# A change to a kernel

A Trainium2 kernel in raw Bass. Each change is traced through the code before it is run; then its result is given, and at the end why.

## The inputs

From the reference program:

~~~python
D_MODEL = 1024
BATCH = 1
SEQ = 512
DEPTH = 1
CHUNK = 64
EPS = 1e-6
GMLP_BLOCK = 128
GMLP_GROUPS = 4
GMLP_GROUP_DIM = 128
GMLP_WIDTH = GMLP_GROUPS * GMLP_GROUP_DIM
HG_HEADS = 8
HG_DK = 128
HG_DV = D_MODEL // HG_HEADS
HG_WIDTH = HG_HEADS * HG_DK
HG_VWIDTH = HG_HEADS * HG_DV
N_BRANCH = 2
D_FF = 4 * D_MODEL
IN_SPLITS = (GMLP_WIDTH, GMLP_WIDTH, HG_WIDTH, HG_WIDTH, HG_VWIDTH, HG_VWIDTH, D_MODEL, D_MODEL)
IN_COLS = sum(IN_SPLITS)
DEPTH_2 = 2
N_EVEN = (DEPTH_2 + 1) // 2
N_ODD = DEPTH_2 // 2
D_FF_2 = 2816
N_MOD = 9
ATT_HEADS = 4
ATT_QK_DIM = 64
ATT_V_DIM = 2 * ATT_QK_DIM
QK_COLS = ATT_HEADS * 2 * ATT_QK_DIM
ATT_WIDTH = ATT_HEADS * ATT_V_DIM
Q_BLOCK = 128
POOL_WINDOWS = (2, 4, 8, 16)
POOL_GROUPS = len(POOL_WINDOWS)
POOL_WIDTH = D_MODEL // 2
POOL_GROUP_DIM = POOL_WIDTH // POOL_GROUPS
AB_IN_WIDTH = 2 * QK_COLS + ATT_WIDTH + POOL_WIDTH
MIX_WIDTH = ATT_WIDTH + POOL_WIDTH
CONV_WIDTH = D_MODEL
CONV_K = 3
_drawn_inputs = setup_inputs
def setup_inputs(seed=0):
    out = dict(first_inputs(seed))
    for name, value in second_inputs(seed + 1).items():
        if name != "x":
            out[name + "_2"] = value
    return out
def setup_inputs(seed=0):
    import zlib
    import numpy as np
    out = dict(_drawn_inputs(seed))
    spreads = {}
    factors = {'gmlp_ln_g': 2.988,
     'gmlp_ln_b': 7.623,
     'hg_norm_g': 2.676,
     'qk_norm_g_2': 8.0,
     'lambda_q1_2': 64.0,
     'lambda_k1_2': 200.0,
     'lambda_q2_2': 4.299,
     'lambda_k2_2': 2.82,
     'subln_g_2': 2.913}
    for name, (base, spread) in spreads.items():
        noise = np.random.default_rng([zlib.crc32(name.encode()), seed]).standard_normal(out[name].shape)
        drawn = base * np.exp(spread * noise) if base else spread * noise
        out[name] = __import__('jax').numpy.asarray(drawn.astype(out[name].dtype))
    for name, factor in factors.items():
        out[name] = (out[name] * factor).astype(out[name].dtype)
    return out
~~~

## The kernel

This version passes the check below. Parts that the changes do not touch are left out, as marked.

~~~python
from contextlib import ExitStack
import concourse.bass as bass
from concourse import mybir
F32 = mybir.dt.float32
F32R = mybir.dt.float32r
I32 = mybir.dt.int32
U8 = mybir.dt.uint8
ALU = mybir.AluOpType
ACT = mybir.ActivationFunctionType
AX = mybir.AxisListType
ds = bass.ds
P = 128
EPS = 1e-6
class Steps:
    def __init__(self, sem, names, reps=1, base=0):
        self.sem, self.names, self.base, self.per = sem, list(names), base, len(names)
        assert len(set(self.names)) == self.per
        self.end = base + reps * self.per
        self.place = {n: k for k, n in enumerate(self.names)}
        self.cursor = 0
    def one(self, name):
        assert self.names[self.cursor % self.per] == name, (name, self.names[self.cursor % self.per])
        self.cursor += 1
        return 1
    def after(self, name, i=0):
        k = self.base + self.place[name] + 1
        return k + i * self.per if isinstance(i, int) else i * self.per + k
    def before(self, i=0):
        return self.base + i * self.per if isinstance(i, int) else i * self.per + self.base
# ... lines 30 to 37 left out
):
    _, S, D = x.shape
    DK = D // P
    NT = S // P
    PAN = 2 * P
# ... lines 43 to 47 left out
    PAIRS = D // PAN
    QUADS = DK // 2
    HALVES = [64, 32, 16, 8, 4, 2, 1]
    LV = len(HALVES)
    LAST = LV - 1
# ... lines 53 to 85 left out
    with ctx:
        cursor = [(nc.sbuf_usable_end - nc.sbuf_bytes_remaining + 31) // 32 * 32]
        def sb(name, shape, dt, offset=None):
            size = {F32: 4, F32R: 4, I32: 4, U8: 1}[dt]
            for n in shape[1:]:
                size *= n
            if offset is None:
                offset = cursor[0]
                cursor[0] = (offset + size + 31) // 32 * 32
            return nc.alloc_sbuf_tensor_at(name, shape, dt, offset=offset)
        def sem(name):
            return ctx.enter_context(nc.semaphore(name))
        xT = sb("xT", [P, DK, S], F32)
        w_raw = sb("w_raw", [P, 2, UNIT], F32)
        w_hi = sb("w_hi", [P, 2, UNIT], F32R)
        w_lo = sb("w_lo", [P, 2, UNIT], F32R)
        a_hi = sb("a_hi", [P, DK, S], F32R)
        a_lo = sb("a_lo", [P, DK, S], F32R)
        KB = 1024
        arena = cursor[0]
        cursor[0] += 82 * KB
# ... lines 107 to 112 stand in the diff
        ones = sb("ones", [P, P], F32)
        half_ones = sb("half_ones", [P, P], F32)
        ident = sb("ident", [P, P], F32)
        causal = sb("causal", [P, P], F32)
        cols = sb("cols", [P, 112], F32)
        mod = sb("mod", [P, 2, MODS], F32)
        b_cols = sb("b_cols", [P, 2, MODS], F32)
        mgain = sb("mgain", [P, 6, DK], F32)
        gate = sb("gate", [P, 6, DK], F32)
        zero8 = sb("zero8", [P, DK], F32)
        c_act = sb("c_act", [P, DK], F32)
        eps_col = sb("eps_col", [P, 1], F32)
        one_col = sb("one_col", [P, 1], F32)
        eps2_col = sb("eps2_col", [P, 1], F32)
        pair_gain = sb("pair_gain", [P, DK], F32)
        square_gain = sb("square_gain", [P, DK], F32)
        small = sb("small", [P, 64], F32)
        ident_r = sb("ident_r", [P, P], F32R, cursor[0])
        causal_r = sb("causal_r", [P, P], F32R, cursor[0] + 4 * P)
        sum_gain = sb("sum_gain", [P, 2, P], F32, cursor[0])
        level_mask = sb("level_mask", [P, LV + 1, P], U8)
        def ar(name, shape, dt, kb):
            return sb(name, shape, dt, arena + kb * KB)
# ... lines 136 to 154 left out
        zi = ar("zi", [P, NT, PAN], F32, 52)
        de = ar("de", [P, 2, 2 * S], F32, 56)
        ql = ar("ql", [P, 2, 2 * S], F32, 64)
        kl = ar("kl", [P, 2, 2 * S], F32, 72)
        def level_scores(v):
            if v >= LAST:
                both = pm[:, :, 0:2 * DIAG].rearrange("p b (t n) -> p b t n", n=DIAG)
                return both[:, :, :, 0:P] if v == LV else both[:, :, :, P:DIAG]
# ... lines 163 to 168 stand in the diff
            return buf[:, :, :].rearrange("p a n -> p (a n)")[:, 0:2 * 768].rearrange("p (h n) -> p h n", h=2)
        eq = per_head(de)
        sc = per_head(ql)
        kd = nt[:, :, 0:384]
        plain_ssq, plain_rstd = ev[:, 1, 0:S], ev[:, 1, S:2 * S]
        gm_in = nt
        gu = ar("gu", [P, GW // P, S], F32, 48)
        gv = ar("gv", [P, NT, GW], F32, 56)
# ... lines 177 to 196 left out
        pm = ctx.enter_context(nc.psum_tensor("pm", [P, 4, S], F32))
# ... lines 198 to 205 left out
        consts_ready = sem("consts_ready")
# ... lines 207 to 214 left out
        s_n_act, s_n_dve, s_n_pe = sem("norm_act"), sem("norm_dve"), sem("norm_pe")
        s_fin_dve = sem("final_norm_dve")
        s_tail_pe, s_tail_dve = sem("tail_half_pe"), sem("tail_half_dve")
        s_r_act, s_r_dve = sem("gates_act"), sem("gates_dve")
        s_h_act, s_h_dve, s_h_pe = sem("hg_act"), sem("hg_dve"), sem("hg_pe")
# ... lines 220 to 241 left out
        norm_act, norm_dve, norm_pe = {}, {}, {}
        ba = bd = bp = 0
        for name in NORMS:
# ... lines 245 to 256 left out
            if name in TAIL:
# ... lines 258 to 260 left out
                norm_act[name] = Steps(s_n_act, names, base=ba)
                ba = norm_act[name].end
                names = [f"add{k}" for k in range(DK - 1)] + [f"t{k}{half}" for half in "ab" for k in range(DK)]
                names += [f"lo{k}" for k in range(DK)]
                norm_dve[name] = Steps(s_n_dve, names, base=bd)
                bd = norm_dve[name].end
                norm_pe[name] = Steps(s_n_pe, ["suma", "sumb"], base=bp)
                bp = norm_pe[name].end
# ... lines 269 to 271 left out
            norm_act[name] = Steps(s_n_act, names, base=ba)
            ba = norm_act[name].end
            names = [f"add{k}" for k in range(DK - 2)] + ["t0"]
            for k in range(1, DK):
                names += [f"t{k}", f"lo{k - 1}"]
            names += [f"lo{DK - 1}"]
            norm_dve[name] = Steps(s_n_dve, names, base=bd)
            bd = norm_dve[name].end
            norm_pe[name] = Steps(s_n_pe, ["sum"] + (["plain_sum"] if name == "00" else []), base=bp)
# ... lines 281 to 299 stand in the diff
        gm_dve = Steps(s_g_dve, [f"bn{t}" for t in range(NT)] + [f"ag{t}" for t in range(NT)]
                       + [f"{n}{t}" for t in range(NT) for n in ("n", "g", "b")] + ["wz", "mb0", "mu0"]
                       + [f"{n}{g + (n != 'dl')}" for g in range(3) for n in ("mb", "mu", "dl")] + ["dl3"])
        gm_pe = Steps(s_g_pe, ["ws", "mix"])
        mix_act = Steps(s_m_act, ["mh"], reps=PAIRS)
        mix_dve = Steps(s_m_dve, ["m", "ml"], reps=PAIRS, base=1)
        ff_act = Steps(s_f_act, [f"hi{v}" for v in range(4)], reps=FFG)
        ff_dve = Steps(s_f_dve, [f"{n}{v}" for v in range(4) for n in ("hid", "lo")], reps=FFG, base=1)
        ada = Steps(s_ada, [f"a{k}" for k in range(DK)], reps=2 * FFG)
        asum = Steps(s_asum, ["tr", "rd"], reps=2 * FFG)
        mod_pe = Steps(s_mod_pe, ["mod"], reps=2 * FFG)
        mod_dve = Steps(s_mod, ["mod"], reps=2 * FFG)
# ... lines 312 to 315 left out
        for l in range(2):
            for j in range(2):
                for g, n in enumerate(GROUPS):
                    ffn_act[l, j, g] = Steps(s_w_act, ["hi"], reps=n // 2, base=ba)
                    ffn_dve[l, j, g] = Steps(s_w_dve, ["lo"], reps=n // 2, base=bd)
                    ba, bd = ffn_act[l, j, g].end, ffn_dve[l, j, g].end
# ... lines 322 to 358 left out
        names_d += ["rs22", "p22", "w22", "mx23", "qn3", "kn3", "rs23", "p23", "w23", "mx30", "mx31",
                    "rs30", "p30", "w30", "y2", "mx32", "rs31", "p31", "w31", "mx33", "rs32", "p32", "w32", "yl2",
# ... lines 361 to 371 left out
        cv_act = Steps(s_c_act, ["hi"], reps=PAIRS)
        cv_dve = Steps(s_c_dve, ["z"] + [f"{n}{it}{b}" for it in range(PAIRS) for n in ("y0", "y1", "y2", "lo")
                                         for b in range(2) if not (n == "lo" and b)])
        out_pe = Steps(s_o_pe, ["t0", "t1", "t2", "h0", "t3a", "t3b"])
        out_dve = Steps(s_o_dve, ["e0", "e1", "x6", "e2", "x7a", "x7b", "e3b"])
        C_MIX, C_FFN, C_FINAL, C_NG, C_CONV, C_PS, C_C, C_SUB, C_HG, C_QG = 0, 8, 16, 24, 72, 96, 100, 108, 109, 110
        def norm_cols(name):
            plain = {"mix": C_MIX, "ffn": C_FFN}
            if name in plain:
                return cols[:, plain[name]:plain[name] + DK], zero8[:, :]
            if name == "00":
# ... lines 383 to 389 stand in the diff
                  "11": U_FFN[1, 0, len(GROUPS) - 1] + GROUPS[-1], "12": U_CO}
        def taken(eng, un, banks=2):
            s = un % 2
            eng.wait_ge(out_taken[s], un - s + 2 + banks)
        def wait_x(eng, name, k):
            taken(eng, x_unit[name] + k // 2, k % 2 + 1)
        block = ctx.enter_context(nc.Block())
        @block.sync
        def _(sp):
# ... lines 399 to 411 left out
            for h, landed in enumerate((first_landed, raw_landed[0])):
                c = slice(h * DK // 2, (h + 1) * DK // 2)
# ... lines 414 to 486 left out
        def _(pool):
            pool.memset(ones[:, :], 1.0).then_inc(consts_ready, 1)
            pool.memset(half_ones[:, :], 0.0).then_inc(consts_ready, 1)
            pool.memset(ident[:, :], 0.0).then_inc(consts_ready, 1)
            pool.memset(causal[:, :], 0.0).then_inc(consts_ready, 1)
            pool.wait_ge(consts_ready, 4)
            pool.affine_select(out=ident[:, :], in_=ident[:, :], compare_op=ALU.not_equal, fill=1.0, base=0,
                               pattern=[[-1, P]], channel_multiplier=1).then_inc(consts_ready, 1)
            pool.affine_select(out=causal[:, :], in_=causal[:, :], compare_op=ALU.is_ge, fill=-1e30, base=0,
                               pattern=[[-1, P]], channel_multiplier=1).then_inc(consts_ready, 1)
            for h in range(2):
                pool.wait_ge(consts_ready, 6 + h)
                pool.memset(half_ones[64 * h:64 * h + 64, 64 * h:64 * h + 64], 1.0).then_inc(consts_ready, 1)
            pool.wait_ge(consts_ready, 8)
            pool.iota(xor_i[:, :], pattern=[[0, P]], base=0, channel_multiplier=1).then_inc(consts_ready, 1)
            pool.iota(col_i[:, :], pattern=[[1, P]], base=0, channel_multiplier=0).then_inc(consts_ready, 1)
            pool.iota(dif_i[:, :], pattern=[[1, P]], base=0, channel_multiplier=-1).then_inc(consts_ready, 1)
            pool.memset(zero8[:, :], 0.0).then_inc(consts_ready, 1)
            pool.memset(eps_col[:, :], EPS).then_inc(consts_ready, 1)
            pool.memset(one_col[:, :], 1.0).then_inc(consts_ready, 1)
            pool.memset(eps2_col[:, :], EPS * EPS).then_inc(consts_ready, 1)
            for h, half in enumerate("ab"):
                for j in (0, 2):
                    pool.wait_ge(s_n_act, norm_act["mix"].after(f"sq{j + 1}{half}"))
# ... lines 511 to 545 left out
        def _(pe):
# ... lines 547 to 606 left out
            def product_tail(slot, un, kc, hi, lo, name, wait_k=None):
                pe.wait_ge(lo_done, 2 * un + 1)
                pe.wait_ge(out_taken[slot], un + 2 - slot)
                for b, cols_ in ((0, slice(0, S)), (1, H[0]), (1, H[1])):
                    for k in range(kc):
# ... lines 612 to 621 left out
                        if cols_ is H[1] and k == kc // 2 - 1:
                            pe.wait_ge(norm_dve[name].sem, norm_dve[name].after(f"add{DK - 2}"))
# ... lines 624 to 632 left out
            def first_products(un, name):
# ... lines 634 to 650 left out
                def low_rows(ks):
                    for k in ks:
                        pe.wait_ge(norm_dve[name].sem, norm_dve[name].after(f"lo{k}"))
# ... lines 654 to 681 left out
            def norm_sum(name):
                pe.wait_ge(norm_dve[name].sem, norm_dve[name].after(f"add{DK - 3}"))
# ... lines 684 to 693 left out
            def normed(name):
                return lambda k: pe.wait_ge(norm_dve[name].sem, norm_dve[name].after(f"lo{k}"))
            def normed_hi(name):
                return lambda k: pe.wait_ge(s_n_act, norm_act[name].after(f"hi{k}"))
            pe.wait_ge(consts_ready, 15)
# ... lines 699 to 705 left out
            def first_sum_of(h):
# ... lines 707 to 711 left out
                mm.then_inc(s_n_pe, norm_pe["mix"].one(f"sum{'ab'[h]}"))
# ... lines 713 to 758 left out
            def pair(p, tokens):
# ... lines 760 to 765 left out
                for v in range(LAST):
                    pe.wait_ge(s_h_dve, hg_dve.after(f"K{v}", p))
                    if v >= 4:
                        pe.wait_ge(s_h_dve, hg_dve.after(f"cp{v - 4}", p))
# ... lines 770 to 775 left out
                pe.wait_ge(s_h_act, hg_act.after("qz", p))
                pe.wait_ge(s_h_dve, hg_dve.after(f"cp{LAST - 1}", p))
# ... lines 778 to 780 left out
                mm.then_inc(s_h_pe, hg_pe.one(f"s{LAST}"))
                ahead(AHEAD[LAST], AHEAD[LV])
                pe.wait_ge(s_h_dve, hg_dve.after("KD", p))
                for h in range(2):
                    for j in range(NT - 1):
# ... lines 786 to 788 left out
                        mm = pe.matmul(dst, kd[:, h, j * P:(j + 1) * P], eq[:, h, o:o + n], start=True, stop=True)
                    mm.then_inc(s_h_pe, hg_pe.one(f"x{h}"))
                ahead(AHEAD[LV], AHEAD[LV + 1])
                pe.wait_ge(s_h_act, hg_act.after("sc1", p))
                pe.wait_ge(out_taken[1], p * 4 + (U_HG + 6))
                for h in range(2):
                    for i in range(NT):
                        dst = pm[:, h, i * P:(i + 1) * P]
                        mm = pe.matmul(dst, zi[:, i, h * P:(h + 1) * P], st[:, h * NT + i, :],
                                       start=True, stop=(i == 0))
                        for j in range(i):
                            o = (0, 384, 640)[j] + (i - 1 - j) * P
                            mm = pe.matmul(dst, zi[:, j, h * P:(h + 1) * P], sc[:, h, o:o + P],
# ... lines 802 to 810 stand in the diff
                pair(p, (3,))
            pair(PAIRS - 1, (2, 3))
            product(0, U_MIX, DK, a_hi, a_lo)
            pe.wait_ge(gm_landed, 4 * 16)
            pe.wait_ge(s_h_dve, hg_dve.end)
            for g in range(4):
                mm = pe.transpose(pm[:, 0, g * P:(g + 1) * P], gm_in[:, 0, g * P:(g + 1) * P], ident[:, :])
            mm.then_inc(s_g_pe, gm_pe.one("ws"))
            product(1, U_MIX + 1, DK, c_hi, c_lo)
# ... lines 820 to 824 left out
            mm.then_inc(s_g_pe, gm_pe.one("mix"))
# ... lines 826 to 846 left out
            def modulation(q):
                pe.wait_ge(s_asum, asum.after("rd", q))
                pe.wait_ge(masks_ready, LV + 4 + 17)
# ... lines 850 to 965 left out
            def output_sum(h):
                pe.wait_ge(s_a_act, at_act.after(f"sqo{h}"))
# ... lines 968 to 1000 left out
            def mixed_step(j):
# ... lines 1002 to 1006 left out
                if b == 0:
                    pe.wait_ge(s_a_dve, at_dve.after(f"pl{k - 4}" if k >= 4 else f"yl{k}"))
# ... lines 1009 to 1029 left out
            def first_sum():
                pe.wait_ge(s_mod, mod_dve.end)
# ... lines 1032 to 1144 left out
        def _(act):
            def done(un):
                act.wait_ge(chunk_done, at(un, 2, 2))
            def weight_hi(un, halves=(0, 1), s=0):
                for h in halves:
# ... lines 1150 to 1154 left out
                    act.activation(w_hi[:, s, part], w_raw[:, s, part], ACT.Copy).then_inc(hi_done, 1)
# ... lines 1156 to 1256 left out
            def first_norm():
# ... lines 1258 to 1263 left out
                def log(half):
                    act.wait_ge(s_n_pe, norm_pe["mix"].after(f"sum{half}"))
# ... lines 1266 to 1272 left out
                def hi(k, half):
                    act.wait_ge(nd.sem, nd.after(f"t{k}{half}"))
                    c = H["ab".index(half)]
                    act.activation(a_hi[:, k, c], rows[k][:, c], ACT.Copy).then_inc(s_n_act, na.one(f"hi{k}{half}"))
                def first_weight_hi(h):
                    act.wait_ge((first_landed, raw_landed[0])[h], 16)
                    part = slice(h * UNIT // 2, (h + 1) * UNIT // 2)
                    act.activation(w_hi[:, 0, part], w_raw[:, 0, part], ACT.Copy).then_inc(hi_done, 1)
# ... lines 1281 to 1317 left out
            def gate_step(p, step):
                if step == "e":
                    act.wait_ge(s_r_dve, fr_dve.after("a", p))
                    act.activation(ev[:, 1, :], ev[:, 1, :], ACT.Exp).then_inc(s_r_act, fr_act.one("e"))
                elif step == "l":
                    act.wait_ge(s_r_act, fr_act.after("e", p))
                    act.activation(hid[:, :], ev[:, 1, :], ACT.Ln, bias=one_col[:, :])\
                        .then_inc(s_r_act, fr_act.one("l"))
                elif step == "eq":
                    done(p * 4 + (U_HG + 1))
                    act.activation(flat(sq[:, :, :]), flat(po[:, 1, :, :]), ACT.Exp, scale=-1.0)\
                        .then_inc(s_r_act, fr_act.one("eq"))
                elif step == "lq":
                    act.wait_ge(s_r_act, fr_act.after("eq", p))
                    act.activation(flat(sq[:, :, :]), flat(sq[:, :, :]), ACT.Ln, bias=one_col[:, :])\
                        .then_inc(s_r_act, fr_act.one("lq"))
                elif step == "rq":
                    act.wait_ge(s_r_act, fr_act.after("lq", p))
                    act.activation(flat(sq[:, :, :]), flat(sq[:, :, :]), ACT.Exp, scale=-1.0)\
                        .then_inc(s_r_act, fr_act.one("rq"))
                elif step == "k":
                    act.wait_ge(s_r_dve, fr_dve.after("t", p))
                    act.activation(kk[:, :], ev[:, 0, :], ACT.Exp).then_inc(s_r_act, fr_act.one("k"))
                elif step == "qc":
                    act.wait_ge(out_taken[1], p * 4 + (U_HG + 4))
                    act.activation(qq[:, :], flat(sq[:, :, :]), ACT.Copy).then_inc(s_r_act, fr_act.one("qc"))
                else:
                    act.wait_ge(s_r_dve, fr_dve.after("Dl0", p))
                    act.activation(de[:, 0, :], de[:, 0, :], ACT.Exp).then_inc(s_r_act, fr_act.one("E0"))
            def output_gate_step(p, step):
                if step == "eo":
                    act.wait_ge(out_taken[0], p * 4 + (U_HG + 6))
                    act.activation(flat(stats[:, :, :]), zo[:, :], ACT.Exp, scale=-1.0)\
                        .then_inc(s_h_act, hg_act.one("eo"))
                elif step == "lo":
                    act.wait_ge(s_h_act, hg_act.after("eo", p))
                    act.activation(flat(stats[:, :, :]), flat(stats[:, :, :]), ACT.Ln, bias=one_col[:, :])\
                        .then_inc(s_h_act, hg_act.one("lo"))
                else:
                    act.wait_ge(s_h_act, hg_act.after("lo", p))
                    act.activation(flat(stats[:, :, :]), flat(stats[:, :, :]), ACT.Exp, scale=-1.0)\
                        .then_inc(s_h_act, hg_act.one("ro"))
# ... lines 1360 to 1371 left out
            def pair(p, more):
                for v in range(1, LV):
                    if v == LAST:
                        act.wait_ge(s_h_dve, hg_dve.after(f"Dr{v}", p))
                        right = de[:, v % 2, :].rearrange("p (b n) -> p b n", n=2)[:, :, 1]
                        act.activation(right, right, ACT.Exp).then_inc(s_h_act, hg_act.one(f"E{v}"))
                        act.wait_ge(s_h_pe, hg_pe.after(f"s{v - 2}", p))
                        act.activation(near[:, :, 0:P], qq[:, :].rearrange("p (t n) -> p t n", n=P), ACT.Copy)\
                            .then_inc(s_h_act, hg_act.one("qz"))
                    else:
                        act.wait_ge(s_h_dve, hg_dve.after(f"Dl{v}", p))
                        act.activation(de[:, v % 2, :], de[:, v % 2, :], ACT.Exp)\
                            .then_inc(s_h_act, hg_act.one(f"E{v}"))
                    if v == 1:
                        output_gate_step(p, "eo")
                    elif v == 2:
                        act.wait_ge(s_r_act, fr_act.after("k", p))
# ... lines 1389 to 1398 left out
                    elif v == 5:
                        act.wait_ge(s_r_act, fr_act.after("qc", p))
# ... lines 1401 to 1409 left out
                act.wait_ge(s_h_dve, hg_dve.after(f"Q{LAST}", p))
                for h in range(2):
                    for j in range(NT - 1):
                        for i in range(j + 1, NT):
                            o = (0, 384, 640)[j] + (i - 1 - j) * P
                            src = cum[:, h * S + i * P:h * S + (i + 1) * P]
                            dst = eq[:, h, o:o + P]
# ... lines 1417 to 1425 left out
                            ins.then_inc(s_h_act, hg_act.one(f"x{h}{j}{i}"))
                act.wait_ge(s_h_dve, hg_dve.after("kd1", p))
                act.activation(kd, kd, ACT.Exp).then_inc(s_h_act, hg_act.one("ekd"))
                for h in range(2):
                    act.wait_ge(s_h_pe, hg_pe.after(f"x{h}", p))
                    act.activation(sc[:, h, :].rearrange("p (b n) -> p b n", b=2), pm[:, 2 * h:2 * h + 2, 0:384],
                                   ACT.Copy).then_inc(s_h_act, hg_act.one(f"sc{h}"))
                act.wait_ge(s_h_dve, hg_dve.after("KD", p))
                if more:
                    gate_step(p + 1, "k")
                    gate_step(p + 1, "qc")
                evac(2, p + 1)
# ... lines 1438 to 1443 stand in the diff
                act.wait_ge(s_h_act, hg_act.after("lno", p))
                act.activation(kl[:, 1, :], kl[:, 1, :], ACT.Exp, scale=-0.5).then_inc(s_h_act, hg_act.one("rso"))
                if more:
                    gate_step(p + 1, "E0")
                else:
                    gelu_staged()
                act.wait_ge(s_h_dve, hg_dve.after("y2", p))
                act.activation(flat(c_hi[:, ds(p * 2, 2), :]), hid[:, :], ACT.Copy)\
                    .then_inc(s_h_act, hg_act.one("yh"))
# ... lines 1453 to 1458 stand in the diff
            for step in ("e", "l", "eq", "lq", "rq", "k", "qc"):
                gate_step(0, step)
                if step == "rq":
                    weight_hi(3, s=1)
            evac(2, 0)
            weight_hi(4, s=0)
            gate_step(0, "E0")
            evac(3, 0)
            weight_hi(5, s=1)
            with act.Fori(0, PAIRS - 1) as p:
                pair(p, True)
            pair(PAIRS - 1, False)
# ... lines 1471 to 1480 left out
            def branches(i, first=False):
                u0 = i * 4 + U_MIX
                for v in range(2):
# ... lines 1484 to 1492 left out
                    if first and v == 0:
                        for g in range(4):
                            act.wait_ge(s_g_dve, gm_dve.after(f"mu{g}"))
                            act.activation(d_hi[:, g, :], gy[:, g, :], ACT.Copy).then_inc(s_g_act, gm_act.one(f"d{g}"))
# ... lines 1497 to 1503 left out
            def hidden_group(g, last=False):
                for k in range(DK):
                    if k < 4:
# ... lines 1507 to 1512 left out
                        act.activation(b_hi[:, 2 * k:2 * k + 2, :].rearrange("p b n -> p (b n)"), hid[:, :],
                                       ACT.Copy).then_inc(s_f_act, ff_act.one(f"hi{k}"))
# ... lines 1515 to 1543 left out
            act.activation(ident_r[:, :], ident[:, :], ACT.Copy).then_inc(s_a_act, at_act.one("ir"))
            act.activation(causal_r[:, :], causal[:, :], ACT.Copy).then_inc(s_a_act, at_act.one("cr"))
            for v in range(2):
                done(U_AB + v)
                if v == 0:
                    act.wait_ge(s_asum, asum.end)
                act.activation(pu[:, 2 * v:2 * v + 2, :].rearrange("p b n -> p (b n)"),
                               po[:, v, :, :].rearrange("p b n -> p (b n)"), ACT.Copy).then_inc(out_taken[v], 2)
# ... lines 1552 to 1590 left out
            def output_squares(h):
                act.wait_ge(s_a_pe, at_pe.after(f"o{h}{NT - 1}"))
                act.activation(ssq[:, :], po[:, 1, 1, :], ACT.Square).then_inc(s_a_act, at_act.one(f"sqo{h}"))
            def output_logs(h):
                act.wait_ge(s_a_pe, at_pe.after(f"ss{h}"))
                act.activation(rstd[:, :], pm[:, 0 if h == 2 else 2, :], ACT.Ln, bias=eps_col[:, :], scale=1.0 / P)\
                    .then_inc(s_a_act, at_act.one(f"lno{h}"))
                act.wait_ge(s_a_act, at_act.after(f"lno{h}"))
                act.activation(rstd[:, :], rstd[:, :], ACT.Exp, scale=-0.5).then_inc(s_a_act, at_act.one(f"rso{h}"))
            def output_hi(h):
                act.wait_ge(s_a_dve, at_dve.after(f"y{h}"))
                act.activation(b_hi[:, h, :], hid[:, 0:S], ACT.Copy).then_inc(s_a_act, at_act.one(f"yh{h}"))
            def pooled_hi(g):
                act.wait_ge(s_a_dve, at_dve.after(f"py{g}"))
                act.activation(b_hi[:, 4 + g, :], nt[:, g % 2, :], ACT.Copy).then_inc(s_a_act, at_act.one(f"ph{g}"))
# ... lines 1606 to 1608 left out
            def weights_turned(k):
                N = (TILES[k][1] + 1) * P
                act.wait_ge(s_a_pe, at_pe.after(f"t{tile[k]}"))
                act.activation(wt[:, k % 2, 0:N], po[:, 1, 0, 0:N], ACT.Copy).then_inc(s_a_act, at_act.one(f"wt{tile[k]}"))
# ... lines 1613 to 1676 left out
            act.activation(ev[:, 1, 0:S], pm[:, 2, :], ACT.Copy).then_inc(s_o_act, 1)
# ... lines 1678 to 1681 left out
        def _(dve):
            def done(un):
                dve.wait_ge(chunk_done, at(un, 2, 2))
            def weight_lo(un, halves=(0, 1), s=0):
                for h in halves:
                    part = slice(h * UNIT // 2, (h + 1) * UNIT // 2)
                    dve.wait_ge(hi_done, at(un, 2, h + 1))
                    dve.tensor_tensor(w_lo[:, s, part], w_raw[:, s, part], w_hi[:, s, part].bitcast(F32),
                                      ALU.subtract).then_inc(lo_done, 1)
# ... lines 1691 to 1716 left out
            def norm_halves(name, u0, rest):
# ... lines 1718 to 1732 left out
                for k in range(DK):
                    dve.wait_ge(s_n_act, na.after(f"hi{k}b"))
                    dve.scalar_tensor_tensor(a_lo[:, k, :], rows[k], shift[:, k:k + 1], a_hi[:, k, :].bitcast(F32),
                                             ALU.add, ALU.subtract).then_inc(nd.sem, nd.one(f"lo{k}"))
# ... lines 1737 to 1849 left out
            dve.wait_ge(consts_ready, 15)
# ... lines 1851 to 1859 left out
            dve.tensor_scalar(level_mask[:, LV, :], dif_i[:, :], 0.0, None, ALU.is_equal).then_inc(masks_ready, 1)
            dve.memset(kl[:, :, :], 0.0).then_inc(masks_ready, 1)
            dve.wait_ge(masks_ready, LV + 4)
            def flat(buf):
                return buf.rearrange("p b n -> p (b n)")
            def decay(p, step):
# ... lines 1866 to 1870 left out
                dve.wait_ge(s_r_act, fr_act.after("l", p))
# ... lines 1872 to 1876 left out
            def query(p):
                dve.wait_ge(s_r_act, fr_act.after("rq", p))
# ... lines 1879 to 1901 left out
            def pair(p, more):
                def scores_there(v):
                    dve.wait_ge(s_h_pe, hg_pe.after(f"s{v}", p))
                    if v:
                        dve.wait_ge(s_h_dve, hg_dve.after(f"cp{v - 1}", p))
                def keep(v):
# ... lines 1908 to 1922 left out
                    dve.copy_predicated(kept, mask.to_broadcast(shape), got).then_inc(s_h_dve, hg_dve.one(f"cp{v}"))
                for v in range(LV):
                    if v + 1 < LV:
                        if v >= 1:
                            dve.wait_ge(s_h_dve, hg_dve.after(f"K{v - 1}", p))
# ... lines 1928 to 1933 left out
                    if v == 0:
                        dve.wait_ge(s_r_act, fr_act.after("E0", p))
                    else:
                        dve.wait_ge(s_h_act, hg_act.after(f"E{v}", p))
# ... lines 1938 to 1940 left out
                    if v == LAST:
                        scores_there(v - 1)
                        dve.tensor_tensor(near[:, :, P:DIAG],
                                          de[:, v % 2, :].rearrange("p (t b n) -> p t b n", t=2 * NT, n=2)[:, :, :, 1],
                                          qq[:, :].rearrange("p (t b n) -> p t b n", t=2 * NT, n=2)[:, :, :, 1],
                                          ALU.mult).then_inc(s_h_dve, hg_dve.one(f"Q{v}"))
                        keep(v - 1)
                        break
                    dve.tensor_tensor(level_queries(v).rearrange("p (b n) -> p b n", n=h), e3[:, :, h:2 * h],
                                      halves(qq[:, :], h)[:, :, h:2 * h], ALU.mult)\
                        .then_inc(s_h_dve, hg_dve.one(f"Q{v}"))
                    if v:
                        scores_there(v - 1)
                    dve.tensor_tensor(halves(kl[:, v % 2, :], h)[:, :, 0:h], e3[:, :, 0:h],
                                      halves(kk[:, :], h)[:, :, 0:h], ALU.mult)\
                        .then_inc(s_h_dve, hg_dve.one(f"K{v}"))
# ... lines 1957 to 1962 left out
                    if v == LV - 2:
                        dve.wait_ge(s_h_act, hg_act.after("ro", p))
                        dve.tensor_tensor(flat(stats[:, :, :]), flat(stats[:, :, :]), zo[:, :], ALU.mult)\
                            .then_inc(s_h_dve, hg_dve.one("so"))
                if more:
                    query(p + 1)
                for h in range(2):
                    if h:
                        scores_there(LAST)
                    c3 = cum[:, h * S:h * S + 384].rearrange("p (t n) -> p t n", n=P)
                    dve.tensor_tensor(kd[:, h, :].rearrange("p (t n) -> p t n", n=P),
                                      c3[:, :, P - 1:P].to_broadcast([P, NT - 1, P]), c3, ALU.subtract)\
                        .then_inc(s_h_dve, hg_dve.one(f"kd{h}"))
                keep(LV)
                dve.wait_ge(s_h_dve, hg_dve.after(f"cp{LV}", p))
                weight_lo(p * 4 + (U_HG + 7), s=1)
                keep(LAST)
                dve.wait_ge(s_h_act, hg_act.after("ekd", p))
                q3 = qq[:, :].rearrange("p (h n) -> p h n", h=2)
                k3 = kk[:, :].rearrange("p (h n) -> p h n", h=2)
                for j in range(NT - 1):
                    o, n = (0, 384, 640)[j], (NT - 1 - j) * P
                    dve.tensor_tensor(eq[:, :, o:o + n], eq[:, :, o:o + n], q3[:, :, (j + 1) * P:S], ALU.mult)\
                        .then_inc(s_h_dve, hg_dve.one(f"QQ{j}"))
                dve.tensor_tensor(kd, kd, k3[:, :, 0:384], ALU.mult).then_inc(s_h_dve, hg_dve.one("KD"))
                if more:
                    sums(p + 1)
# ... lines 1990 to 1995 stand in the diff
                                         ALU.mult, ALU.mult).then_inc(s_h_dve, hg_dve.one("y1"))
                dve.wait_ge(s_h_dve, hg_dve.after("y1", p))
                dve.tensor_tensor(hid[:, :], hid[:, :], flat(stats[:, :, :]), ALU.mult)\
                    .then_inc(s_h_dve, hg_dve.one("y2"))
                dve.wait_ge(s_h_act, hg_act.after("yh", p))
                dve.tensor_tensor(flat(c_lo[:, ds(p * 2, 2), :]), hid[:, :],
                                  flat(c_hi[:, ds(p * 2, 2), :]).bitcast(F32),
                                  ALU.subtract).then_inc(s_h_dve, hg_dve.one("yl"))
# ... lines 2004 to 2012 left out
            with dve.Fori(0, PAIRS - 1) as p:
                pair(p, True)
            pair(PAIRS - 1, False)
# ... lines 2016 to 2047 left out
            def branches(i, first=False):
                u0 = i * 4 + U_MIX
                for v in range(2):
# ... lines 2051 to 2060 left out
                    if first and v == 0:
                        dve.wait_ge(s_g_pe, gm_pe.after("mix"))
# ... lines 2063 to 2071 left out
                dve.tensor_tensor(b_lo[:, ds(i * 2, 2), :].rearrange("p b n -> p (b n)"), hid[:, :],
                                  b_hi[:, ds(i * 2, 2), :].rearrange("p b n -> p (b n)").bitcast(F32),
                                  ALU.subtract).then_inc(s_m_dve, mix_dve.one("ml"))
# ... lines 2075 to 2114 left out
            dve.wait_ge(masks_ready, LV + 5)
# ... lines 2116 to 2128 left out
            def hidden_group(g, first=False, last=False):
                for k in range(4 if last else DK):
                    un = g * 8 + U_FF + k
                    s = k % 2
                    if k < 4:
# ... lines 2134 to 2139 left out
                        dve.tensor_tensor(b_lo[:, 2 * k:2 * k + 2, :].rearrange("p b n -> p (b n)"), hid[:, :],
                                          b_hi[:, 2 * k:2 * k + 2, :].rearrange("p b n -> p (b n)").bitcast(F32),
                                          ALU.subtract).then_inc(s_f_dve, ff_dve.one(f"lo{k}"))
# ... lines 2143 to 2227 left out
            def ffn(l, j, before):
                if (l, j) == (0, 0):
                    norm("00", before)
                for g, n in enumerate(GROUPS):
                    fd, fa = ffn_dve[l, j, g], ffn_act[l, j, g]
                    m0 = U_FFN[l, j, g] - U_FFN[l, j, 0]
                    def pair(i, ada):
# ... lines 2235 to 2248 left out
                        dve.tensor_tensor(b_lo[:, ds(i * 2, 2), :].rearrange("p b n -> p (b n)"), hid[:, :],
                                          b_hi[:, ds(i * 2, 2), :].rearrange("p b n -> p (b n)").bitcast(F32),
                                          ALU.subtract).then_inc(s_w_dve, fd.one("lo"))
# ... lines 2252 to 2261 left out
                    if (l, j, g) == (0, 0, 0):
                        dve.wait_ge(s_fin_dve, fin_dve.end)
# ... lines 2264 to 2347 left out
            def output_scaled(h):
                if h:
                    dve.wait_ge(s_a_dve, at_dve.after(f"yl{h - 1}"))
                dve.wait_ge(s_a_act, at_act.after(f"rso{h}"))
                dve.scalar_tensor_tensor(hid[:, 0:S], po[:, 1, 1, :], small[:, 5:6], rstd[:, :],
                                         ALU.mult, ALU.mult).then_inc(s_a_dve, at_dve.one(f"y{h}"))
            def output_lo(h):
                dve.wait_ge(s_a_act, at_act.after(f"yh{h}"))
                dve.tensor_tensor(b_lo[:, h, :], hid[:, 0:S], b_hi[:, h, :].bitcast(F32), ALU.subtract)\
                    .then_inc(s_a_dve, at_dve.one(f"yl{h}"))
# ... lines 2358 to 2408 left out
            dve.wait_ge(s_mods, mods.end)
# ... lines 2410 to 2414 left out
            for it in range(PAIRS):
# ... lines 2416 to 2434 left out
                dve.wait_ge(s_c_dve, cv_dve.after(f"y2{it}1"))
# ... lines 2436 to 2438 left out
                dve.tensor_tensor(b_lo[:, 2 * it:2 * it + 2, :].rearrange("p b n -> p (b n)"), hid[:, :],
                                  b_hi[:, 2 * it:2 * it + 2, :].rearrange("p b n -> p (b n)").bitcast(F32),
                                  ALU.subtract).then_inc(s_c_dve, cv_dve.one(f"lo{it}0"))
# ... lines 2442 to 2468 left out
~~~

## The check

Each version is built for the chip and then run in the instruction-level simulator with its race detector on. The run must end, and the outputs must be finite and agree with the reference within bounds. A version can fail by a data race, a semaphore race, a deadlock, NaN or inf, wrong values, a read of memory that it has not written, or a refusal by the build. The simulator fills memory that was never written with NaN and refuses most reads of bytes that still belong to an earlier tile.

## Change 1, to the kernel above

~~~diff
--- before.py
+++ after.py
@@ -107,6 +107,7 @@
         sq = sb("sq", [P, 2, S], F32)
         stats = sb("stats", [P, 2, S], F32)
         ssq, rstd = stats[:, 0, :], stats[:, 1, :]
+        nt_place = cursor[0]
         nt = sb("nt", [P, 2, S], F32)
         ev = sb("ev", [P, 2, 2 * S], F32)
         hid = sb("hid", [P, 2 * S], F32)
@@ -163,6 +164,9 @@
             return pm[:, (v + 2) % 4, :].rearrange("p (t n) -> p t n", n=P // 2)
         DIAG = P + P // 2
         near = ql[:, :, :].rearrange("p a n -> p (a n)")[:, 0:2 * NT * DIAG].rearrange("p (t n) -> p t n", n=DIAG)
+        ones_r = sb("ones_r", [P, P], F32R, nt_place + 4 * 384)[:, :]
+        square_hi = ar("square_hi", [P, 2 * S], F32R, 72)[:, :]
+        square_lo = ar("square_lo", [P, 2 * S], F32R, 76)[:, :]
         def level_queries(v):
             return ql[:, 0, 0:S] if v % 2 == 0 else ql[:, 1, S:2 * S]
         def per_head(buf):
@@ -281,19 +285,19 @@
             bp = norm_pe[name].end
         fin_dve = Steps(s_fin_dve, ["sqg", "sqe", "sum6", "sum7"] + [f"p{k}" for k in range(DK)]
                         + [f"x{k}" for k in range(DK)])
-        fr_act = Steps(s_r_act, ["e", "l", "eq", "lq", "rq", "k", "qc", "E0"], reps=PAIRS)
+        fr_act = Steps(s_r_act, ["e", "l", "eq", "lq", "rq", "k", "qc", "E0"], reps=PAIRS, base=1)
         fr_dve = Steps(s_r_dve, ["a", "lf", "t"] + [f"cum{j}" for j in range(2 * NT)]
                        + ["T12", "st", "Dr0", "Dl0"], reps=PAIRS)
         hg_act = Steps(s_h_act, ["E1", "eo", "E2", "E3", "lo", "E4", "ro", "E5", "E6", "qz"]
                        + [f"x{h}{j}{i}" for h in range(2) for j in range(NT - 1) for i in range(j + 1, NT)]
-                       + ["ekd", "sc0", "sc1", "sqo", "lno", "rso", "yh"], reps=PAIRS)
+                       + ["ekd", "sc0", "sc1", "sqo", "sqh", "lno", "rso", "yh"], reps=PAIRS)
         lv_names = []
         for v in range(LV):
             if v + 1 < LV:
                 lv_names += [f"Dr{v + 1}"] + ([f"Dl{v + 1}"] if v + 1 < LAST else [])
             lv_names += [f"Q{v}"] + ([f"K{v}"] if v < LAST else []) + ([f"cp{v - 1}"] if v else [])
             lv_names += ["so"] if v == LV - 2 else []
-        hg_dve = Steps(s_h_dve, lv_names + ["kd0", "kd1", f"cp{LV}", f"cp{LAST}", "QQ0", "QQ1", "QQ2", "KD", "y1", "y2", "yl"],
+        hg_dve = Steps(s_h_dve, lv_names + ["kd0", "kd1", f"cp{LV}", f"cp{LAST}", "QQ0", "QQ1", "QQ2", "KD", "sql", "y1", "y2", "yl"],
                        reps=PAIRS, base=1)
         hg_pe = Steps(s_h_pe, [f"s{v}" for v in range(LV)] + ["x0", "x1", "o", "ss"], reps=PAIRS)
         gm_act = Steps(s_g_act, ["gv0", "gu0", "gu1", "ln", "rs", "ws"] + [f"d{g}" for g in range(4)])
@@ -383,7 +387,7 @@
                 return pair_gain[:, :], mod[:, 0, 0:DK]
             l, j = int(name[0]), int(name[1])
             return mgain[:, 3 * l + j, :], mod[:, l, 3 * j * DK:(3 * j + 1) * DK]
-        AHEAD = [12, 17, 22, 27, 32, 37, 40, 53, 56, 60]
+        AHEAD = [12, 17, 22, 27, 32, 37, 40, 53, 56, 61]
         x_unit = {"ffn": U_OUT, "00": U_FF + 8 * FFG - 4,
                   "01": U_FFN[0, 0, len(GROUPS) - 1] + GROUPS[-1], "02": U_ABO,
                   "10": U_FFN[0, 1, len(GROUPS) - 1] + GROUPS[-1],
@@ -802,9 +806,12 @@
                                            start=False, stop=(j == i - 1))
                 mm.then_inc(s_h_pe, hg_pe.one("o"))
                 ahead(AHEAD[LV + 1], AHEAD[LV + 2])
-                pe.wait_ge(s_h_act, hg_act.after("sqo", p))
+                pe.wait_ge(s_h_act, hg_act.after("sqh", p))
+                pe.wait_ge(s_h_dve, hg_dve.after("sql", p))
                 for h in range(2):
-                    mm = pe.matmul(pm[:, 2 + h, :], ones[:, :], kl[:, 1, h * S:(h + 1) * S], start=True, stop=True)
+                    c = slice(h * S, (h + 1) * S)
+                    pe.matmul(pm[:, 2 + h, :], ones_r, square_hi[:, c], start=True, stop=False)
+                    mm = pe.matmul(pm[:, 2 + h, :], ones_r, square_lo[:, c], start=False, stop=True)
                 mm.then_inc(s_h_pe, hg_pe.one("ss"))
                 ahead(AHEAD[LV + 2], 64)
             with pe.Fori(0, PAIRS - 1) as p:
@@ -1438,6 +1445,8 @@
                 weight_hi(p * 4 + (U_HG + 8), s=0)
                 act.wait_ge(s_h_pe, hg_pe.after("o", p))
                 act.activation(kl[:, 1, :], flat(pm[:, 0:2, :]), ACT.Square).then_inc(s_h_act, hg_act.one("sqo"))
+                act.wait_ge(s_h_act, hg_act.after("sqo", p))
+                act.activation(square_hi, kl[:, 1, :], ACT.Copy).then_inc(s_h_act, hg_act.one("sqh"))
                 act.wait_ge(s_h_pe, hg_pe.after("ss", p))
                 act.activation(kl[:, 1, :], flat(pm[:, 2:4, :]), ACT.Ln, bias=eps_col[:, :], scale=1.0 / P)\
                     .then_inc(s_h_act, hg_act.one("lno"))
@@ -1453,6 +1462,9 @@
                 if more:
                     evac(3, p + 1)
                     weight_hi(p * 4 + (U_HG + 9), s=1)
+            act.wait_ge(consts_ready, 15)
+            act.wait_ge(norm_dve["mix"].sem, norm_dve["mix"].end)
+            act.activation(ones_r, ones[:, :], ACT.Copy).then_inc(s_r_act, 1)
             log_exp_table()
             evac(0, 0)
             weight_hi(2, s=0)
@@ -1990,6 +2002,9 @@
                     dve.wait_ge(s_h_pe, hg_pe.after("o", p))
                     clear_scores()
                     exponents(0, s_r_dve, fr_dve)
+                dve.wait_ge(s_h_act, hg_act.after("sqh", p))
+                dve.tensor_tensor(square_lo, kl[:, 1, :], square_hi.bitcast(F32), ALU.subtract)\
+                    .then_inc(s_h_dve, hg_dve.one("sql"))
                 weight_lo(p * 4 + (U_HG + 8), s=0)
                 dve.wait_ge(s_h_act, hg_act.after("rso", p))
                 dve.scalar_tensor_tensor(hid[:, :], flat(pm[:, 0:2, :]), cols[:, C_HG:C_HG + 1], kl[:, 1, :],
~~~

### Trace

1. The hunks, in order.
- `nt_place`: records the byte offset of `nt`.
- New names: `ones_r` (F32R, [128,128]) at `nt_place + 4*384`; `square_hi` at arena 72 KiB and `square_lo` at arena 76 KiB, each [128,1024] F32R.
- Steps: `fr_act` gets base=1 on `s_r_act`; `hg_act` gains "sqh"; `hg_dve` gains "sql".
- `AHEAD[9]` goes from 60 to 61.
- PE `pair`: waits on "sqh" and "sql"; two accumulating matmuls per bank pm[:,2+h] replace one.
- ACT `pair`: a Copy from `kl[:,1,:]` to `square_hi`.
- ACT prologue: two waits, a Copy from `ones` to `ones_r`, and +1 on `s_r_act`.
- DVE `pair`: `square_lo = kl[:,1,:] - square_hi`.

2. Bytes, with S=512, NT=4, PAIRS=4. `kl` is [P,2,1024] fp32 at 72 KiB, so `kl[:,0,:]` covers 72–76 KiB and `kl[:,1,:]` covers 76–80 KiB. `square_hi` is therefore exactly `kl[:,0,:]`, and `square_lo` is exactly `kl[:,1,:]`. "sql" is an in-place operation with identical element positions. No space is added.

`ones_r` covers nt bytes 1536–2047, which is `nt[:,0,384:512]`. `kd = nt[:, :, 0:384]` covers bytes 0–1535 and 2048–3583, so the two are disjoint.

3. Is `ones_r` written in order? `pool.memset(ones)` is the first of 15 increments, and ACT waits for `consts_ready` ≥ 15. If the "mix" norm uses `nt` as scratch, `act.wait_ge(norm_dve["mix"].sem, norm_dve["mix"].end)` covers DVE's accesses. The norm's own lines are left out.

PE's first read follows "sqh" of p=0. That step descends from waits such as `fr_act.after("rq",0)` = 1+4+1 = 6 in DVE's `query`. The sixth increment of `s_r_act` includes the prologue's +1, which is attached to the Copy itself. The write is complete before that chain continues.

The later user `gm_in = nt` is filled by lines that are left out. PE reads `gm_in[:,0,0:512]` after `gm_landed`, and that range contains `ones_r`. Its loader is gated by some wait chosen when `kd` was nt's last user, and the printed lines do not show which. The last "ss" at p=3 is now a later reader of nt than "x1". This is an open risk that the text cannot settle.

4. Counts on `s_r_act`. The prologue gives 1, "e" of p=0 gives 2, and `after("e",0)` = 1+0+1 = 2, which agrees. Only ACT increments this semaphore, and all printed waits go through `after`. The end value is 1+32 = 33.

`hg_act` order in code: sc1, sqo, sqh, lno, rso, yh, which matches the list. `hg_dve` order: KD, sql, y1, which also matches. The `Steps.one` asserts hold.

5. `AHEAD`. With LV=7, the "o" step is followed by `ahead(AHEAD[8], AHEAD[9])` = (56,61) and "ss" by `ahead(61,64)`. The ranges still tile up to 64, and one item moves in front of the new waits. The body of `ahead` is left out.

6. Is there a deadlock? PE "ss" needs "sqh" and "sql". "sqh" needs "sqo", which needs "o". "sql" needs "sqh" and whatever precedes it on DVE: `sums(p+1)`, the wait on "o", `clear_scores`, and `exponents`.

The new instruction sits before `weight_lo(p*4+U_HG+8, s=0)`, so that `weight_lo` now waits indirectly on "o". ACT's `weight_hi` for the same unit precedes "sqo" on its queue and is unaffected. PE reaches "o" by way of `taken`, "sc1" and "KD", none of which come after "sql" in the same trip. In the `more` case DVE already waited for "o" at this spot. No cycle shows in the printed lines.

7. Hazards on `kl[:,1,:]`.
- "sqo" writes it.
- "sqh" reads it after `wait_ge(after("sqo"))`.
- "sql" reads and rewrites it after "sqh", which implies "sqo".
- PE reads it after "sql".
- "lno" overwrites it after `hg_pe.after("ss")`.

The "ss" increment sits on the last matmul. The Trainium skill, "TensorE: Matmul & The Clock Gate", states that matmuls start and end in program order, so all four are done. The chain is closed.

8. Hazards on `kl[:,0,:]`, newly written by "sqh". Earlier accesses in the trip are K0, K2 and K4 (DVE writes to `kl[:, v % 2, :]`) and their score matmuls s0, s2 and s4, which precede "o" on PE. "sqh" follows "o", so this side is ordered.

The next write is K0 of p+1. On DVE it follows y1, which waits for "rso", then "lno", then "ss". PE's read of `square_hi` has finished by then. "sql" itself is complete, since "ss" waited for it. No race arises here.

9. Contents of `kl[:,0,:]`. Before the loop stands `dve.memset(kl[:, :, :], 0.0)`. The K writes cover only `halves(kl[:, v % 2, :], h)[:, :, 0:h]`, the left half of each 2h block. For v=0, h=64, so columns 0–63 of every 128 are written and columns 64–127 are not.

Do those unwritten columns need to be zero? Even in the passing code they do not stay zero. K2 (h=16, blocks of 32) writes columns 64–79 and 96–111, and K4 (h=4) writes more. On p=1, s0 meets those leftovers. `kl[:,1,:]` is also fully overwritten each trip by sqo, lno and rso, and K1, K3 and K5 then reuse it.

Stale finite values in the unwritten halves are therefore part of the design. Scores are selected by `copy_predicated(kept, mask..., got)` with `level_mask`, and each key column only affects its own score row. The memset serves to make the bytes initialised and finite.

After the change the stale content is a rounded square of the head output, which is finite when "sqo" is finite. Those same squares already pass through `kl[:,1,:]`. Values are likely unaffected.

10. PSUM flags. For each h, the first matmul has `start=True` and the second `start=False`, both into the whole bank pm[:,2+h,:] (512 fp32, 128 partitions). The Trainium skill, "PSUM — Partial Sum Buffer", says the first clears the bank's written-bits and overwrites, and the second adds where the bit is set. Banks 2 and 3 are separate, so the groups do not disturb each other. DVE's "sql" touches no PSUM, and the earlier ACT reads of banks 2–3 ("sc1") precede "sqh" on the waited chain through "o".

11. Legality and names. ACT Copy into F32R has the form of `w_hi`/`ident_r`, and the DVE subtract into F32R with a bitcast second input has the form of `w_lo`. Both matmul operands are F32R, [128,128] and [128,512], at 4-byte-aligned offsets. Each new name is written in full under that name before its first read: `ones_r` by the prologue, `square_hi` by "sqh", `square_lo` by "sql".

One aliasing point remains. On p≥1 the score matmuls may read unwritten halves of `kl[:,0,:]` under the name `kl`, while those bytes were last written as `square_hi`. The extent of that read is in left-out lines. For slot 1, "lno" rewrites everything as `kl`, so it is clean. For slot 0, nothing printed rewrites the right halves as `kl`. If s0 reads 128-column key tiles, as the memset suggests, columns such as 84–87 still belong to `square_hi`. The check refuses most reads of bytes belonging to another tile, and that would apply here if it tracks these fixed-offset aliases.

12. Weighing. The semaphores, banks and orderings in the printed lines close, and hi plus lo reproduces the fp32 sum. Two risks remain. The first, at p=1, is the read of `kl[:,0,:]` over bytes last written as `square_hi`. The second is the unseen load of `gm_in` over `ones_r`. Both rest on left-out lines. The riskiest printed access, K0 of p+1 over `square_hi`, is closed by `dve.wait_ge(s_h_act, hg_act.after("rso", p))`. On the printed lines the version is expected to pass.

Verdict before the run: it passes the check (chance of passing: 62 in 100).

### Result

The version read memory that it had not written, or went out of bounds.

~~~text
RuntimeError: Attempt to read data for sbuf tensor kl_103 (id: 60) accessed memory that's potentially conflicting with
  - square_hi_105 (line 95, 
~~~

## Trying a fix

Steps 9 and 11 found it: `square_hi` takes all of `kl[:,0,:]` (72–76 KiB), and the next K0 reclaims only left halves as `kl`, which fits the message's `kl_103` and `square_hi_105`; the rest is cut. Likely reader: s0, p=1. The repair can rewrite the right halves as `kl` after "ss".

~~~diff
--- before.py
+++ after.py
@@ -298,5 +298,5 @@
             lv_names += [f"Q{v}"] + ([f"K{v}"] if v < LAST else []) + ([f"cp{v - 1}"] if v else [])
             lv_names += ["so"] if v == LV - 2 else []
-        hg_dve = Steps(s_h_dve, lv_names + ["kd0", "kd1", f"cp{LV}", f"cp{LAST}", "QQ0", "QQ1", "QQ2", "KD", "sql", "y1", "y2", "yl"],
+        hg_dve = Steps(s_h_dve, lv_names + ["kd0", "kd1", f"cp{LV}", f"cp{LAST}", "QQ0", "QQ1", "QQ2", "KD", "sql", "kz", "y1", "y2", "yl"],
                        reps=PAIRS, base=1)
         hg_pe = Steps(s_h_pe, [f"s{v}" for v in range(LV)] + ["x0", "x1", "o", "ss"], reps=PAIRS)
@@ -2008,4 +2008,5 @@
                 weight_lo(p * 4 + (U_HG + 8), s=0)
                 dve.wait_ge(s_h_act, hg_act.after("rso", p))
+                dve.memset(kl[:, 0, :], 0.0).then_inc(s_h_dve, hg_dve.one("kz"))
                 dve.scalar_tensor_tensor(hid[:, :], flat(pm[:, 0:2, :]), cols[:, C_HG:C_HG + 1], kl[:, 1, :],
                                          ALU.mult, ALU.mult).then_inc(s_h_dve, hg_dve.one("y1"))
~~~

The wait on "rso" implies "ss", so PE has finished with `square_hi` when "kz" zeroes the slot as `kl`. The existing wait on "y1" also covers "kz" before the next K0. Slot 1 is already rewritten by "lno". The list and the code agree on the new count. Left are the unseen load of `gm_in` over `ones_r`, and an unseen user of 72–76 KiB in the last trip. Both seem less likely than a pass. Chance of passing: 74 in 100.

The patched version passed the check.

The run confirms that rewriting the right halves as `kl` after "ss" removes the refusal; it does not show that "s0" was the reader, which the try guessed from left-out lines, and the patched version was not run on a chip. If the mask lines discard the scores of those columns, as inferred below, the zeros change no result and the patch only quiets the check. It adds a 1024-column DVE memset each trip, ahead of "y1". It could instead follow a wait on "ss", before the wait on "rso".

## Why change 1 failed

The rule comes from the check: most reads under one name of bytes last written under another are refused. In the passing kernel, `dve.memset(kl[:, :, :], 0.0)` wrote these bytes as `kl`, and no printed line of the `pair` functions wrote them under another name.

Likely only the checker objects: `kl[:, 1, :]` already carries nonzero leftovers from "rso" into odd levels, and `copy_predicated` selects the scores kept. The mask lines are left out, and a chip was not run.

The trace in hindsight. Step 11 reached the fault, then added "if it tracks these fixed-offset aliases", and step 12 set the risk aside with "Both rest on left-out lines." The refusal was a stated rule of the check, and nothing exempted aliases. Step 9 was about the values, which is a separate matter from ownership.

At "s0" of p=1 only K0 has written to slot 0 since "sqh", so all of columns 64–127 of every 128 are foreign; step 11's columns 84–87 stay so even after K2 and K4. The second risk, `gm_in` over `ones_r`, was not reported by the simulator in the patched version.

To carry over. When a new name is placed over a buffer that a loop reuses, check whether the old name rewrites every byte it reads on the next trip. In this check, a buffer that is cleared once before the loop, and inside it is read more widely than it is written, cannot, for most reads, lend its bytes to another name unless they are written again under the old name before that read.
